# A change to a kernel

A Trainium2 kernel in raw Bass. Each change is traced through the code before it is run; then its result is given, and at the end why.

## The inputs

From the reference program:

~~~python
D_MODEL = 4096
BATCH = 1
SEQ = 256
DEPTH = 1
CHUNK = 64
WINDOW = 128
WIN_CHUNKS = WINDOW // CHUNK
ATTN_HEAD_DIM = 128
ATTN_Q_HEADS = D_MODEL // 256
ATTN_KV_HEADS = ATTN_Q_HEADS // 4
ATTN_WIDTH = ATTN_Q_HEADS * ATTN_HEAD_DIM
KV_WIDTH = ATTN_KV_HEADS * ATTN_HEAD_DIM
HGRN_HEADS = D_MODEL // 256
HGRN_EXPAND = 128
HGRN_HEAD_V = 128
HGRN_WIDTH = HGRN_HEADS * HGRN_EXPAND
HGRN_V_WIDTH = HGRN_HEADS * HGRN_HEAD_V
SPLITS = (ATTN_WIDTH, KV_WIDTH, KV_WIDTH, ATTN_WIDTH,
          HGRN_WIDTH, HGRN_WIDTH, HGRN_V_WIDTH, HGRN_V_WIDTH,
          D_MODEL, D_MODEL)
N_IN = int(sum(SPLITS))
SPLIT_POINTS = tuple(int(p) for p in np.cumsum(SPLITS)[:-1])
EPS = 1e-6
kernel_name = "hybrid_swa_sink_hgrn2_gated_merge"
_drawn_inputs = setup_inputs
def setup_inputs(seed: int = 0) -> dict:
    key = jax.random.key(seed)
    ks = jax.random.split(key, 10)
    f32 = jnp.float32
    x = jax.random.normal(ks[0], (BATCH, SEQ, D_MODEL), f32)
    norm_gain = 1.0 + 0.02 * jax.random.normal(ks[1], (DEPTH, D_MODEL), f32)
    w_in = jax.random.normal(ks[2], (DEPTH, D_MODEL, N_IN), f32) * D_MODEL ** -0.5
    attn_sinks = 0.5 * jax.random.normal(ks[3], (DEPTH, ATTN_Q_HEADS), f32)
    lb_logits = jax.random.normal(ks[4], (DEPTH + 1, HGRN_WIDTH), f32)
    hgrn_norm_gain = 1.0 + 0.02 * jax.random.normal(ks[5], (DEPTH, HGRN_V_WIDTH), f32)
    w_up_attn = jax.random.normal(ks[6], (DEPTH, ATTN_WIDTH, D_MODEL), f32) * ATTN_WIDTH ** -0.5
    w_up_hgrn = jax.random.normal(ks[7], (DEPTH, HGRN_V_WIDTH, D_MODEL), f32) * HGRN_V_WIDTH ** -0.5
    w_out = jax.random.normal(ks[8], (DEPTH, D_MODEL, D_MODEL), f32) * D_MODEL ** -0.5
    final_norm_gain = 1.0 + 0.02 * jax.random.normal(ks[9], (D_MODEL,), f32)
    return {"x": x, "norm_gain": norm_gain, "w_in": w_in, "attn_sinks": attn_sinks,
            "lb_logits": lb_logits, "hgrn_norm_gain": hgrn_norm_gain,
            "w_up_attn": w_up_attn, "w_up_hgrn": w_up_hgrn, "w_out": w_out,
            "final_norm_gain": final_norm_gain}
def setup_inputs(seed=0):
    import zlib
    import numpy as np
    out = dict(_drawn_inputs(seed))
    spreads = {}
    factors = {'norm_gain': 5.871, 'attn_sinks': 8.0, 'hgrn_norm_gain': 8.0, 'final_norm_gain': 2.81}
    for name, (base, spread) in spreads.items():
        noise = np.random.default_rng([zlib.crc32(name.encode()), seed]).standard_normal(out[name].shape)
        drawn = base * np.exp(spread * noise) if base else spread * noise
        out[name] = __import__('jax').numpy.asarray(drawn.astype(out[name].dtype))
    for name, factor in factors.items():
        out[name] = (out[name] * factor).astype(out[name].dtype)
    return out
~~~

## The kernel

This version passes the check below. Parts that the changes do not touch are left out, as marked.

~~~python
from contextlib import ExitStack
import concourse.bass as bass
from concourse import mybir
P = 128
F32 = mybir.dt.float32
F32R = mybir.dt.float32r
ALU = mybir.AluOpType
ACT = mybir.ActivationFunctionType
AX = mybir.AxisListType
AX_X = AX.X
SEQ = 256
TT = SEQ // P
D = 4096
KT = D // P
HD = 128
HEADS = 16
KVH = 4
GH = 4
GROUPS = HEADS // GH
CHUNK = 64
CHUNKS = SEQ // CHUNK
BLK = GH * HD
WID = HEADS * HD
UT = WID // P
NB = D // BLK
# ... lines 26 to 44 left out
T_ID = T_SCAN + SEQ
# ... lines 46 to 51 left out
FINAL = [0, BLK] + [D - BLK - i * 2 * BLK for i in (2, 1, 0)] + [D]
BY_DVE, BY_ACT = [0, 2, 4], [1, 3]
RING = 4
KEPT = 4
SPLIT = KT - RING - KEPT
# ... lines 57 to 59 left out
N_HG = GROUPS * 4 * KT
N_KV = N_HG + 2 * KT
N_AT = N_KV + GROUPS * 2 * KT
N_GATE = 2 * KT + 2 * UT
N_MERGE = N_AT + NB * N_GATE
LEVEL_ARGS = [22, 23, 24, 25, 26]
SUB = 32
SUBS = P // SUB
HG_TURN = {20: [0], 29: [1], 30: [2, 3], 0: [4], 8: [5, 6, 7], 9: [8, 9, 10], 10: [11, 12, 13], 11: [14, 15]}
# ... lines 69 to 74 stand in the diff
P_AT = {5: [0, 1, 2], 6: [3, 4, 5], 7: [6, 7, 8], 8: [9, 10, 11], 9: [12, 13, 14, 15]}
Y_FROM = 4
HG_STAGE = 12
HG_COPY = 16
Y_AT = [0, 2] + [GH * (j - 1) for j in range(2, NB)]
def count(base, per=0, it=0):
    def c(k=0, unit=1):
        if isinstance(it, int):
            return (base + per * it + k) // unit
        assert per % unit == 0
        return it * (per // unit) + (base + k) // unit
    return c
def build(nc, x, norm_gain, w_in, attn_sinks, lb_logits, hgrn_norm_gain, w_up_attn, w_up_hgrn,
          w_out, final_norm_gain, tables, out):
    ctx = ExitStack()
    with ctx:
        def sb(name, shape, dt=F32):
            return ctx.enter_context(nc.sbuf_tensor(name, shape, dt))
        def sem(name):
            return ctx.enter_context(nc.semaphore(name))
        raw = sb("raw", [P, RING, 2, BLK])
        w_hi = sb("w_hi", [P, RING, BLK], F32R)
        w_lo = sb("w_lo", [P, RING, BLK], F32R)
        h_hi = sb("h_hi", [P, KT, SEQ], F32R)
        h_lo = sb("h_lo", [P, KT, SEQ], F32R)
        region_base = nc.sbuf_base
        sb("branch_region", [P, 4 * UT * SEQ])
        proj_base = nc.sbuf_base
        sb("proj_region", [P, NB * GH * SEQ])
        k_att = sb("k_att", [P, GH, SEQ])
        v_att = sb("v_att", [P, TT, BLK])
        tab = sb("tab", [P, T_ALL])
        vec = sb("vec", [P, 80])
        lb = sb("lb", [P, HEADS])
        oml = sb("oml", [P, HEADS])
        sink = sb("sink", [P, HEADS])
# ... lines 111 to 116 stand in the diff
            for s in shape[1:]:
                n *= s
            return nc.alloc_sbuf_tensor_at(name, shape, dt, offset=base), base + n
        a_hi, b1 = at(region_base, "a_hi", [P, UT, SEQ], F32R)
        a_lo, b2 = at(b1, "a_lo", [P, UT, SEQ], F32R)
        b_hi, b3 = at(b2, "b_hi", [P, UT, SEQ], F32R)
# ... lines 123 to 131 left out
        osq, q = at(q, "osq", [P, TT, HD])
        msq, q = at(q, "msq", [P, 8])
        rs, q = at(q, "rs", [P, 8])
        bb, q = at(q, "bb", [P, TT, BLK])
        turn_h, q = at(q, "turn_h", [P, TT, BLK])
        land_h, q = at(q, "land_h", [P, GH, SEQ])
        assert q <= b2
# ... lines 139 to 143 left out
        sq_o, q = at(q, "sq_o", [P, BLK])
        proj, _ = at(proj_base, "proj", [P, NB, GH * SEQ])
        kept_hi, q = at(proj_base, "kept_hi", [P, KEPT, BLK], F32R)
        kept_lo, q = at(q, "kept_lo", [P, KEPT, BLK], F32R)
        sq_x, q = at(proj_base, "sq_x", [P, SQ])
        sq_v, q = at(q, "sq_v", [P, SQ])
        warm, q = at(q, "warm", [P, P])
        q = proj_base + 4 * 4 * GH * SEQ
# ... lines 152 to 166 stand in the diff
        lev = ctx.enter_context(nc.psum_tensor("lev", [P, 2 * 512], F32))
        mis = ctx.enter_context(nc.psum_tensor("mis", [P, 512], F32))
        outp = ctx.enter_context(nc.psum_tensor("outp", [P, 512], F32))
        w_landed = [sem(f"w_landed{i}") for i in range(RING)]
        hi_ready = sem("hi_ready")
        lo_ready = sem("lo_ready")
        pe_done = sem("pe_done")
        tile0_done = sem("tile0_done")
        ident_in, tab_in, vec_in, sink_in = sem("ident_in"), sem("tab_in"), sem("vec_in"), sem("sink_in")
        x_landed = [sem(f"x_landed{i}") for i in range(len(X_CUTS) - 1)]
        eps_set, warm_set = sem("eps_set"), sem("warm_set")
        xsq, xsq_v = sem("xsq"), sem("xsq_v")
        xs_sum, xs_root, xs_rs = sem("xs_sum"), sem("xs_root"), sem("xs_rs")
        x_tr, h_hi_done, h_lo_done = sem("x_tr"), sem("h_hi_done"), sem("h_lo_done")
        vec_tr, vec_ready = sem("vec_tr"), sem("vec_ready")
        lb_chain, lb_exp, lb_ready = sem("lb_chain"), sem("lb_exp"), sem("lb_ready")
        staged = sem("staged")
        f_turned, q_turned, k_turned, qa_turned = sem("f_turned"), sem("q_turned"), sem("k_turned"), sem("qa_turned")
        f_ready, q_ready, qa_ready = sem("f_ready"), sem("q_ready"), sem("qa_ready")
        silu_done, i_copied, v_copied = sem("silu_done"), sem("i_copied"), sem("v_copied")
        fg_done, kf_done, ln_done, g_done = sem("fg_done"), sem("kf_done"), sem("ln_done"), sem("g_done")
        dec_args, dec_done, dec_mul = sem("dec_args"), sem("dec_done"), sem("dec_mul")
        levels_done, cross_done, cross_copied = sem("levels_done"), sem("cross_done"), sem("cross_copied")
        ends_used, masked, att_done = sem("ends_used"), sem("masked"), sem("att_done")
        ho_done, osq_done, root_done, rs_done = sem("ho_done"), sem("osq_done"), sem("root_done"), sem("rs_done")
        bb_done, bb_turned, bb_tr, b_hi_done, b_lo_done = sem("bb_done"), sem("bb_turned"), sem("bb_tr"), sem("b_hi_done"), sem("b_lo_done")
# ... lines 193 to 199 stand in the diff
        xr_in = [sem("xr_in0"), sem("xr_in1")]
        res_done, rsq_done, gained = sem("res_done"), sem("rsq_done"), sem("gained")
        fs_sum, fs_root, fs_rs, stored = sem("fs_sum"), sem("fs_root"), sem("fs_rs"), sem("stored")
        fin_v, fin_s = sem("fin_v"), sem("fin_s")
        ident = tab[:, T_ID:T_ID + P]
# ... lines 205 to 211 left out
        def level_scores(t, i):
# ... lines 213 to 215 left out
            elif i in INNER:
                o = lev[:, t * 512 + (i - 1) * half:t * 512 + i * half]
# ... lines 218 to 224 left out
        def near_scores(t):
            return lev[:, (t + 1) * 512 - NEAR:(t + 1) * 512]
        spots = [lev[:, 0:512], lev[:, 512:1024], mis[:, :], outp[:, :]]
        def heads(slot):
            return proj[:, bass.ds(slot, 1), :].rearrange("p one (h t) -> p (one h) t", h=GH)
        def flat(slot):
            return proj[:, bass.ds(slot, 1), :].rearrange("p one n -> p (one n)")
        def rows(slot):
            return proj[:, bass.ds(slot, 1), :].rearrange("p one (t n) -> p (one t) n", t=TT)
        def hinted(engine, end, first=1):
            return nc.Fori(first, end, engines=(engine.engine,), hint_back_edge=True)
        land = heads(NB - 1)
# ... lines 237 to 240 left out
        def _(sp):
# ... lines 242 to 252 left out
            def load_first(w, col):
                def load_w(i):
# ... lines 255 to 257 left out
                    sp.dma_start(raw[:, r, :, :], w[:, 2 * i:2 * i + 2, bass.ds(col, BLK)]).then_inc(w_landed[r], 16)
# ... lines 259 to 312 left out
        def _(pe):
# ... lines 314 to 334 left out
            def hgrn_side(k, hd, slot, b, groups, turn_bb=False):
                if k == 8:
                    pe.wait_ge(dec_mul, hd(1))
                    nc.tensor.matmul(outp[:, SEQ:SEQ + P], decay[:, L_X, 0:P], decay[:, L_X, P:SEQ],
# ... lines 339 to 345 left out
                if k == 20:
# ... lines 347 to 349 left out
                    iv = rows(slot + 2)[:, :, b * HD:(b + 1) * HD]
                    nc.tensor.matmul(outp[:, 0:P], at_m[:, 0, :], iv[:, 0, :], start=True, stop=True)
                    nc.tensor.matmul(outp[:, P:SEQ], at_m[:, 1, :], iv[:, 1, :], start=True, stop=False)
                    m = nc.tensor.matmul(outp[:, P:SEQ], cross[:, :], iv[:, 0, :], start=False, stop=True)
                    m.then_inc(ho_done, 1)
                if k == 28 and turn_bb:
                    pe.wait_ge(bb_done, hd(1))
                    for t in range(TT):
                        m = nc.tensor.transpose(mis[:, t * P:(t + 1) * P], bb[:, t, b * HD:(b + 1) * HD], ident)
                    m.then_inc(bb_tr, 1)
            def attn_scores(k, hd, g):
                if k == 13:
                    pe.wait_ge(qw_done, hd(1))
# ... lines 363 to 369 stand in the diff
                    vh = v_att[:, :, bass.ds(g * HD, HD)]
# ... lines 371 to 380 stand in the diff
                    nc.tensor.matmul(mis[:, 0:P], warm[:, :], warm[:, :], start=True, stop=True)
            pe.wait_ge(warm_set, 1)
            keep_warm(WARM)
            pe.wait_ge(vec_in, 48)
            pe.wait_ge(ident_in, 16)
            nc.tensor.transpose(outp[:, 0:80], vrow[0:80, :], ident[0:80, 0:80]).then_inc(vec_tr, 1)
            def input_pair(p):
# ... lines 388 to 392 left out
                for i in range(2):
                    for t in range(TT):
                        kt = 2 * p + i
                        m = nc.tensor.transpose(spots[p % 4][:, (i * TT + t) * P:(i * TT + t + 1) * P],
                                                x_in[:, t, kt * P:(kt + 1) * P], ident)
                m.then_inc(x_tr, 1)
            def hgrn_group(n, g, hd, prev_slot, side):
                before = [(i_copied, g), (silu_done, g), (staged, g * 2 + 1), (staged, g * 2 + 2)]
                for b in range(4):
                    free = before[b] if side or b >= 2 else None
                    for k in range(KT):
                        kk = b * KT + k
                        if not side and b == 0 and k % 2 == 0:
                            pe.wait_ge(h_lo_done, k // 2 + 1)
                        step_r(n, kk, b % 2, h_hi, h_lo, k, k == KT - 1, free)
                        if side:
# ... lines 409 to 416 left out
            with hinted(pe, GROUPS, 2) as g:
                hgrn_group(count(0, 4 * KT, g), g, count(-GH, GH, g), ((g + 1) % 2) * 4, True)
            last_set = ((GROUPS - 1) % 2) * 4
            n = count(N_HG)
            before = [(i_copied, GROUPS), (silu_done, GROUPS), (staged, 2 * GROUPS + 1), (v_copied, 1)]
            for b in range(4):
                for k in range(KT):
# ... lines 424 to 426 left out
                    hgrn_side(k, lambda i, b=b: (GROUPS - 1) * GH + b + i, last_set, b, GROUPS, turn_bb=True)
# ... lines 428 to 431 left out
            def attn_blocks(n, hd, g):
                before = [(staged, g + (2 * GROUPS + 2)), (silu_done, g + (GROUPS + 1))]
                for b in range(2):
                    for k in range(KT):
                        kk = b * KT + k
# ... lines 437 to 450 stand in the diff
                    pe.wait_ge(a_lo_done, HEADS)
                    pe.wait_ge(b_lo_done, HEADS)
                for k in range(UT):
                    step_r(n, 2 * KT + k, 0, a_hi, a_lo, k, k == UT - 1, (sig_a_done, j + 1))
                for k in range(UT):
                    step_r(n, 2 * KT + UT + k, 1, b_hi, b_lo, k, k == UT - 1, (sig_b_done, j + 1))
            merge(count(N_AT), 0, True)
            with hinted(pe, NB) as j:
# ... lines 459 to 465 left out
            project(count(N_MERGE), [(ya_done, NB), (yb_part, NB)], True)
            with hinted(pe, NB // 2 - 1) as m:
                project(count(N_MERGE, 2 * KT, m), [(res_done, m * 4 - 2), (res_done, m * 4)], False)
            def last_columns(n, free):
                for k in range(SPLIT):
                    step_r(n, k, 1, h_hi, h_lo, k, False, free)
                for t in range(TT):
                    o, tok = acc[:, 1, t * BLK:(t + 1) * BLK], slice(t * P, (t + 1) * P)
# ... lines 474 to 493 left out
        def _(act):
            def round_step(n, k, fresh=False):
# ... lines 496 to 499 left out
                nc.scalar.activation(w_hi[:, k % RING, :], raw[:, (k // 2) % RING, k % 2, :], ACT.Copy).then_inc(hi_ready, 1)
            def round_last(n, k):
# ... lines 502 to 508 left out
                nc.scalar.activation(to, raw[:, (k // 2) % RING, k % 2, :], ACT.Copy).then_inc(hi_ready, 1)
# ... lines 510 to 516 left out
            def hgrn_epilogue(b, par, n_end, slot, g):
                if b == 2:
                    act.wait_ge(pe_done, n_end)
                    scaled(rows(slot + 2), par, ACT.Copy).then_inc(i_copied, 1)
# ... lines 521 to 528 left out
            def hgrn_copy(b, g, slot):
                act.wait_ge(f_turned if b == 0 else q_turned, g + 1)
                nc.scalar.activation(flat(slot + b), land_h[:, :, :].rearrange("p h t -> p (h t)"), ACT.Copy
# ... lines 532 to 540 left out
            def hgrn_side(k, hd, groups, slot, b, last=False):
                if k == 13:
                    act.wait_ge(cross_done, hd(1))
                    nc.scalar.activation(cross[:, :], outp[:, SEQ:SEQ + P], ACT.Copy).then_inc(cross_copied, 1)
                if k == 24:
                    act.wait_ge(ho_done, hd(1))
                    for t in range(TT):
                        m = nc.scalar.activation(osq[:, t, :], outp[:, t * P:(t + 1) * P], ACT.Square, scale=SCALE,
# ... lines 549 to 552 left out
                if k == 31 and last:
                    act.wait_ge(bb_tr, b + 1)
                    nc.scalar.activation(b_hi[:, bass.ds(hd(0), 1), :].rearrange("p one t -> p (one t)"), mis[:, 0:SEQ], ACT.Copy,
                                         scale=vec[:, bass.ds(hd(64), 1)]).then_inc(b_hi_done, 1)
            def b_rounded(k, hd):
                if k in B_HI_AT:
# ... lines 559 to 565 stand in the diff
                    for t in range(TT):
# ... lines 567 to 575 stand in the diff
                    nc.scalar.activation(qw[:, :], heads(qslot)[:, b, :], ACT.Copy, scale=SCALE).then_inc(qw_done, 1)
            act.dma_start(vrow[32:64, :], lb_logits.rearrange("a (c p) -> (a c) p", p=P)).then_inc(vec_in, 16)
            act.dma_start(vrow[64:80, :], hgrn_norm_gain.rearrange("a (c p) -> (a c) p", p=P)).then_inc(vec_in, 16)
            act.wait_ge(eps_set, 1)
            nc.scalar.activation(small[:, 0:1], eps_t[:, :], ACT.Sqrt)
            def x_squares(i):
# ... lines 582 to 587 left out
            def input_pair(p):
                act.wait_ge(x_tr, p + 1)
                for i in range(2):
                    kt = 2 * p + i
                    m = nc.scalar.activation(h_hi[:, kt, :], spots[p % 4][:, i * SEQ:(i + 1) * SEQ], ACT.Copy, scale=vec[:, kt:kt + 1])
# ... lines 593 to 596 left out
            def hgrn_group(n, hd, g, slot, prev_slot, side, prior=None, first=False):
                for b in range(4):
                    for k in range(KT):
# ... lines 600 to 613 left out
                        else:
                            if b == 0 and k == B_HI_AT[0] and prior is not None:
                                act.wait_ge(bb_turned, prior[1])
# ... lines 617 to 629 left out
                        if b == 0 and prior is not None:
                            b_rounded(k, prior[0])
                        if side or b == 3:
# ... lines 633 to 635 left out
            with hinted(act, GROUPS, 2) as g:
                hgrn_group(count(0, 4 * KT, g), count(-GH, GH, g), g, (g % 2) * 4, ((g + 1) % 2) * 4, True,
                           (count(-2 * GH, GH, g), g - 1))
            last_set = ((GROUPS - 1) % 2) * 4
            n = count(N_HG)
            for b in range(4):
                for k in range(KT):
                    if b == 3 and k == 28:
                        act.wait_ge(qa_ready, 1)
                    if b == 0 and k == B_HI_AT[0]:
                        act.wait_ge(bb_turned, GROUPS - 1)
                    round_step(n, b * KT + k)
                    if k == HG_STAGE:
                        if b == 0:
                            hgrn_epilogue(3, 1, n(0), last_set, GROUPS)
                        elif b == 1:
                            stage(turn_h, 0, n(KT), ACT.Copy)
                        elif b == 2:
                            act.wait_ge(pe_done, n(2 * KT))
                            scaled(v_att, 1, ACT.Copy).then_inc(v_copied, 1)
                        elif b == 3:
                            act.wait_ge(k_turned, 1)
                            stage(turn_h, 0, n(3 * KT), ACT.Copy)
                    hgrn_side(k, lambda i, b=b: (GROUPS - 1) * GH + b + i, GROUPS, last_set, b, last=True)
                    if b == 0:
                        b_rounded(k, lambda i: (GROUPS - 2) * GH + i)
                    if b < 3:
# ... lines 663 to 669 stand in the diff
                    for k in range(KT):
# ... lines 671 to 676 stand in the diff
                            scaled(rows(((g + 1) % 2) * 2 + 1), 1, ACT.Silu).then_inc(silu_done, 1)
                        if k == 7 and b == 1:
                            stage(turn_a, 0, n(KT), ACT.Copy)
                        if k == 25 and b == 1:
# ... lines 681 to 690 stand in the diff
            def merge(n, j, side):
# ... lines 692 to 697 stand in the diff
                    if side and k < 2 * KT:
                        h0 = (GROUPS - 1) * GH + k // 16
                        if k < 48:
                            attn_load(k % 16, GROUPS - 1, ((GROUPS - 1) % 2) * 2, k // 16 + 1)
# ... lines 702 to 708 stand in the diff
                    if k == 2 * KT + 3:
                        act.wait_ge(pe_done, n(2 * KT))
                        scaled(sig_b, 1, ACT.Sigmoid).then_inc(sig_b_done, 1)
            merge(count(N_AT), 0, True)
            with hinted(act, NB) as j:
                merge(count(N_AT, N_GATE, j), j, False)
            def project(n, first, a, last=False):
                for b in range(2):
                    for k in range(KT):
                        if first and b == 0 and k in Y_AT:
                            j = Y_AT.index(k)
                            act.wait_ge(y_ready, j + 1)
                            nc.scalar.activation(h_hi[:, j * GH:(j + 1) * GH, :], heads(j), ACT.Copy).then_inc(y_hi_done, 1)
                        if last and b == 1:
# ... lines 723 to 727 left out
            def squares(i):
                for t in range(TT):
                    act.wait_ge(res_done, i * 2 + (t + 1))
                    m = nc.scalar.activation(sq_o[:, :], xr[:, t, bass.ds(i * BLK, BLK)], ACT.Square,
                                             accum_out=ssq[:, t, bass.ds(i, 1)])
# ... lines 733 to 735 left out
            with hinted(act, NB // 2 - 1) as m:
                project(count(N_MERGE, 2 * KT, m), False, count(0, 2, m))
            project(count(N_MERGE, 2 * KT, NB // 2 - 1), False, count(0, 2, NB // 2 - 1), last=True)
            nc.scalar.activation(small[:, 6:7], eps_t[:, :], ACT.Sqrt)
            act.wait_ge(gained, NB - 1)
            for t in range(TT):
                act.wait_ge(res_done, (NB - 1) * 2 + t + 1)
                nc.scalar.activation(sq_o[:, :], xr[:, t, D - BLK:D], ACT.Square, accum_out=ssq[:, t, NB - 1:NB]).then_inc(rsq_done, 1)
# ... lines 744 to 746 left out
                for i in BY_ACT:
                    cols = slice(FINAL[i], FINAL[i + 1])
                    nc.scalar.activation(xr[:, t, cols], xr[:, t, cols], ACT.Copy, scale=small[:, 4 + t:5 + t]).then_inc(fin_s, 1)
        @block.vector
        def _(dve):
            def rest_step(n, k):
                dve.wait_ge(hi_ready, n(k + 1))
                nc.vector.tensor_tensor(w_lo[:, k % RING, :], raw[:, (k // 2) % RING, k % 2, :],
                                        w_hi[:, k % RING, :].bitcast(F32), ALU.subtract).then_inc(lo_ready, 1)
            def turn_part(dst, rows_sb, i):
                a, q = i // SUBS, i % SUBS
                src = rows_sb[a * SUB:(a + 1) * SUB].rearrange("p t (h q r) -> p q t h r", h=GH, q=SUBS)[:, q]
                to = dst[q * SUB:(q + 1) * SUB].rearrange("p h (t a j) -> p a t h j", t=TT, a=SUBS)[:, a]
                return nc.vector.transpose(to, src)
# ... lines 761 to 765 left out
            def rest_last(n, k):
                dve.wait_ge(hi_ready, n(k + 1))
                kept = SPLIT <= k < SPLIT + KEPT
                hi, lo = (kept_hi[:, k - SPLIT, :], kept_lo[:, k - SPLIT, :]) if kept else (w_hi[:, k % RING, :], w_lo[:, k % RING, :])
                nc.vector.tensor_tensor(lo, raw[:, (k // 2) % RING, k % 2, :], hi.bitcast(F32), ALU.subtract).then_inc(lo_ready, 1)
            def hgrn_ahead(k, hd, f_count, slot, b):
                if k == 18:
# ... lines 773 to 775 left out
                    nc.vector.tensor_scalar(fg[:, :], f, oml[:, bass.ds(hd(0), 1)], lb[:, bass.ds(hd(0), 1)], ALU.mult, ALU.add).then_inc(fg_done, 1)
# ... lines 777 to 781 left out
                if k in LEVEL_ARGS:
# ... lines 783 to 790 left out
                    last = nc.vector.tensor_tensor(dv[:, :, 1, :], gv[:, :, 1, :], mid, ALU.subtract)
                    if i == 4:
                        last.then_inc(dec_args, 1)
                if k == 28:
                    gv = g_view.rearrange("p (c t) -> p c t", t=CHUNK)
                    end = gv[:, :, CHUNK - 1:CHUNK].broadcast_to([P, CHUNKS, CHUNK])
                    nc.vector.tensor_tensor(decay[:, L_END, :].rearrange("p (c t) -> p c t", t=CHUNK), end, gv,
                                            ALU.subtract).then_inc(dec_args, 1)
            def hgrn_side(k, hd, z_count, slot, b, last=False):
                if k in range(1, 8):
# ... lines 801 to 803 left out
                    if k == 1:
                        dve.wait_ge(kf_done, hd(1))
                        dve.wait_ge(q_ready, z_count)
# ... lines 807 to 846 left out
                if k == 27:
                    dve.wait_ge(rs_done, hd(1))
                    dve.wait_ge(silu_done, z_count)
                    for t in range(TT):
                        m = nc.vector.scalar_tensor_tensor(bb[:, t, b * HD:(b + 1) * HD], outp[:, t * P:(t + 1) * P], rs[:, t:t + 1],
                                                           rows(slot + 3)[:, t, b * HD:(b + 1) * HD], ALU.mult, ALU.mult)
                    m.then_inc(bb_done, 1)
                if k == 31 and last:
                    dve.wait_ge(b_hi_done, hd(1))
                    hi = b_hi[:, bass.ds(hd(0), 1), :].rearrange("p one t -> p (one t)").bitcast(F32)
                    nc.vector.scalar_tensor_tensor(b_lo[:, bass.ds(hd(0), 1), :].rearrange("p one t -> p (one t)"), mis[:, 0:SEQ],
                                                   vec[:, bass.ds(hd(64), 1)], hi, ALU.mult, ALU.subtract).then_inc(b_lo_done, 1)
            def bb_turn(k):
                for i in B_TURN.get(k, []):
                    m = turn_part(land_h, bb, i)
                    if i == SUBS * SUBS - 1:
                        m.then_inc(bb_turned, 1)
            def b_rest(k, hd):
                if k in B_LO_AT:
                    u = B_LO_AT.index(k)
# ... lines 867 to 873 stand in the diff
                    nc.vector.tensor_tensor(s_sb[:, cuts[0]], lev[:, 0:P], tab[:, T_AM:T_AM + P], ALU.add)
                    nc.vector.tensor_tensor(s_sb[:, cuts[1]], lev[:, P:P + SEEN], tab[:, T_AM + P:T_AM + P + SEEN], ALU.add
                                            ).then_inc(s_masked, 1)
                if k == 2:
                    dve.wait_ge(s_masked, hd(1))
                    nc.vector.reduce_max(mx[:, 0:1], s_sb[:, cuts[0]], AX_X)
                    nc.vector.reduce_max(mx[:, 1:2], s_sb[:, cuts[1]], AX_X).then_inc(mx_done, 1)
                    dve.wait_ge(mx_done, hd(1))
                    nc.vector.tensor_scalar(negm[:, 0:TT], mx[:, 0:TT], sink[:, bass.ds(hd(0), 1)], -1.0, ALU.max, ALU.mult
                                            ).then_inc(negm_done, 1)
                if k == min(P_AT):
                    dve.wait_ge(p_exp, hd(1))
                if k in P_AT:
                    for i in P_AT[k]:
                        a, q = i // SUBS, i % SUBS
                        src = s_sb[a * SUB:(a + 1) * SUB].rearrange("p (i q r) -> p q i r", i=3, q=SUBS)[:, q]
                        to = p_t[q * SUB:(q + 1) * SUB].rearrange("p i (a j) -> p a i j", a=SUBS)[:, a]
                        m = nc.vector.transpose(to, src)
                    if k == max(P_AT):
                        m.then_inc(p_turned, 1)
                if k == max(P_AT) + 1:
                    nc.vector.tensor_tensor(den[:, 0:TT], rowsum[:, 0:TT], esink[:, 0:TT], ALU.add).then_inc(den_done, 1)
                    dve.wait_ge(den_done, hd(1))
                    nc.vector.reciprocal(rden[:, 0:TT], den[:, 0:TT]).then_inc(rden_done, 1)
                if k == 13:
                    dve.wait_ge(rden_done, hd(1))
# ... lines 900 to 909 stand in the diff
                                            ALU.subtract).then_inc(a_lo_done, 1)
            nc.vector.memset(warm[:, :], 0.0).then_inc(warm_set, 1)
            nc.vector.memset(eps_t[:, :], EPS).then_inc(eps_set, 1)
            dve.wait_ge(vec_tr, 1)
            nc.vector.tensor_copy(vec[:, :], outp[:, 0:80]).then_inc(vec_ready, 1)
# ... lines 915 to 921 left out
            def input_pair(p):
                dve.wait_ge(h_hi_done, p + 1)
                for i in range(2):
                    kt = 2 * p + i
                    m = nc.vector.scalar_tensor_tensor(h_lo[:, kt, :], spots[p % 4][:, i * SEQ:(i + 1) * SEQ], vec[:, kt:kt + 1],
                                                       h_hi[:, kt, :].bitcast(F32), ALU.mult, ALU.subtract)
# ... lines 928 to 932 left out
            def lower_bound(k):
                if k == 1:
# ... lines 935 to 939 left out
                    nc.vector.tensor_tensor(lbw[:, 0:16], l0, lbw[:, 32:48], ALU.subtract)
                    nc.vector.tensor_tensor(lbw[:, 16:32], l1, lbw[:, 32:48], ALU.subtract).then_inc(lb_chain, 1)
# ... lines 942 to 950 left out
            def hgrn_group(n, hd, g, slot, prev_slot, side, prior=None):
                for b in range(4):
                    for k in range(KT):
# ... lines 954 to 963 left out
                        if b == 0 and k == B_LO_AT[0] and prior is not None:
                            dve.wait_ge(b_hi_done, prior(GH))
# ... lines 966 to 995 left out
                        if b == 0 and prior is not None:
                            b_rest(k, prior)
                        if b == 3:
                            hgrn_ahead(k, lambda i: hd(GH + i), g + 1, slot, 0)
                        elif side:
# ... lines 1001 to 1003 left out
            with hinted(dve, GROUPS, 2) as g:
                hgrn_group(count(0, 4 * KT, g), count(-GH, GH, g), g, (g % 2) * 4, ((g + 1) % 2) * 4, True, count(-2 * GH, GH, g))
            last_set = ((GROUPS - 1) % 2) * 4
            n = count(N_HG)
            for b in range(4):
                for k in range(KT):
                    if b == 0 and k == B_LO_AT[0]:
                        dve.wait_ge(b_hi_done, (GROUPS - 1) * GH)
                    if k == HG_COPY + 1 and b == 1:
                        dve.wait_ge(staged, 2 * GROUPS + 1)
                    if k == min(QA_FIRST) and b == 3:
                        dve.wait_ge(staged, 2 * GROUPS + 2)
# ... lines 1016 to 1018 left out
                    if b == 3:
                        for i in QA_FIRST.get(k, []):
                            m = turn_part(heads(0), turn_h, i)
                            if i == SUBS * SUBS - 1:
                                m.then_inc(qa_ready, 1)
                    hgrn_side(k, lambda i, b=b: (GROUPS - 1) * GH + b + i, GROUPS, last_set, b, last=True)
                    if b == 0 and k < HG_COPY:
                        bb_turn(k)
                    if b == 0:
                        b_rest(k, lambda i: (GROUPS - 2) * GH + i)
                    if b < 3:
# ... lines 1030 to 1036 stand in the diff
                    for k in range(KT):
                        kk = b * KT + k
# ... lines 1039 to 1058 stand in the diff
                        y_turn(k, y_turned)
                    if k == 2 * KT + UT + 3:
                        dve.wait_ge(pe_done, n(2 * KT + UT))
                        dve.wait_ge(sig_a_done, j + 1)
                        nc.vector.tensor_tensor(flat(j), flat(j), acc[:, 0, :], ALU.mult).then_inc(ya_done, 1)
            def add_b(j, n_end):
# ... lines 1065 to 1071 left out
            def y_turn(k, done):
                if Y_FROM <= k < Y_FROM + SUBS * SUBS:
                    m = turn_part(land, y_row, k - Y_FROM)
                    if k == Y_FROM + SUBS * SUBS - 1:
                        m.then_inc(done, 1)
            merge(count(N_AT), 0, True)
            with hinted(dve, NB) as j:
                merge(count(N_AT, N_GATE, j), j, False)
            def residual(i, par, n_end):
                cols = bass.ds(i * BLK, BLK)
                for t in range(TT):
# ... lines 1083 to 1086 left out
                    nc.vector.tensor_tensor(xr[:, t, cols], xr[:, t, cols], acc[:, par, t * BLK:(t + 1) * BLK], ALU.add
# ... lines 1088 to 1093 left out
            def project(n, first, a, last=False):
                for b in range(2):
                    for k in range(KT):
                        if first and b == 0 and k in Y_AT:
                            j = Y_AT.index(k)
                            dve.wait_ge(y_hi_done, j + 1)
                            nc.vector.tensor_tensor(h_lo[:, j * GH:(j + 1) * GH, :], heads(j),
                                                    h_hi[:, j * GH:(j + 1) * GH, :].bitcast(F32), ALU.subtract).then_inc(y_lo_done, 1)
                        if first and b == 0 and k == Y_FROM:
                            dve.wait_ge(y_done, NB)
# ... lines 1104 to 1121 left out
            dve.wait_ge(xr_in[1], (NB // 2) * 32)
            dve.wait_ge(gained, NB - 1)
            last = slice(D - BLK, D)
            for t in range(TT):
                if t == 0:
                    dve.wait_ge(tile0_done, NB)
                else:
                    dve.wait_ge(pe_done, N_MERGE + NB * KT)
                nc.vector.tensor_tensor(xr[:, t, last], xr[:, t, last], acc[:, 1, t * BLK:(t + 1) * BLK], ALU.add).then_inc(res_done, 1)
                dve.wait_ge(rsq_done, (NB - 1) * 2 + t + 1)
# ... lines 1132 to 1177 left out
~~~

## The check

Each version is built for the chip and then run in the instruction-level simulator with its race detector on. The run must end, and the outputs must be finite and agree with the reference within bounds. A version can fail by a data race, a semaphore race, a deadlock, NaN or inf, wrong values, a read of memory that it has not written, or a refusal by the build. The simulator fills memory that was never written with NaN and refuses most reads of bytes that still belong to an earlier tile.

## Change 1, to the kernel above

~~~diff
--- before.py
+++ after.py
@@ -69,6 +69,9 @@
 B_TURN = {29: [0], 30: [1, 2], 31: [3], 0: [4], 8: [5, 6, 7], 9: [8, 9, 10], 10: [11, 12, 13], 11: [14, 15]}
 B_HI_AT = [14, 15, 16, 17]
 B_LO_AT = [28, 29, 30, 31]
+AA_TURN = {29: [0], 30: [1, 2], 31: [3], 0: [4, 5], 1: [6], 3: [7, 8], 4: [9, 10], 10: [11], 11: [12, 13], 12: [14, 15]}
+A_HI_AT = {14: [0], 17: [1, 2], 18: [3]}
+A_LO_AT = {26: [0], 27: [1], 28: [2], 30: [3]}
 FIRST_TURN = {17: [0, 1], **{k: [k - 16] for k in range(18, KT)}}
 QA_FIRST = {14: [0], 16: [1], 18: [2, 3], 20: [4, 5], 21: [6, 7], 22: [8, 9], 23: [10, 11], 24: [12, 13], 25: [14, 15]}
 QA_AT = {10: [0, 1], 11: [2, 3], 12: [4, 5], 14: [6, 7], 15: [8], 16: [9, 10], 17: [11], 19: [12, 13], 20: [14, 15]}
@@ -111,6 +114,12 @@
         ssq = sb("ssq", [P, TT, NB])
         small = sb("small", [P, 16])
         sums = sb("sums", [P, TT, SQ_N])
+        mx = sb("mx", [P, 8])
+        negm = sb("negm", [P, 8])
+        rowsum = sb("rowsum", [P, 8])
+        esink = sb("esink", [P, 8])
+        den = sb("den", [P, 8])
+        rden = sb("rden", [P, 8])
         eps_t = sb("eps_t", [P, 1])
         def at(base, name, shape, dt=F32):
             n = 4
@@ -152,15 +161,9 @@
         s_sb, q = at(q, "s_sb", [P, P + SEQ])
         p_t, q = at(q, "p_t", [P, 3, P])
         qw, q = at(q, "qw", [P, SEQ])
-        aa, q = at(q, "aa", [P, TT, HD])
-        mx, q = at(q, "mx", [P, 8])
-        negm, q = at(q, "negm", [P, 8])
-        rowsum, q = at(q, "rowsum", [P, 8])
-        esink, q = at(q, "esink", [P, 8])
-        den, q = at(q, "den", [P, 8])
-        rden, q = at(q, "rden", [P, 8])
+        aa, q = at(q, "aa", [P, TT, BLK])
         turn_a, q = at(q, "turn_a", [P, TT, BLK])
-        assert q <= proj_base + 4 * NB * GH * SEQ
+        assert q <= proj_base + 4 * (NB - 1) * GH * SEQ
         sig_b = k_att[:, :, :].rearrange("p h t -> p (h t)").rearrange("p (t n) -> p t n", t=TT)
         y_row = v_att
         acc = ctx.enter_context(nc.psum_tensor("acc", [P, 2, 2 * BLK], F32))
@@ -193,7 +196,7 @@
         qw_done, score_done, s_masked, mx_done, negm_done = sem("qw_done"), sem("score_done"), sem("s_masked"), sem("mx_done"), sem("negm_done")
         unseen_zero = sem("unseen_zero")
         p_exp, den_done, rden_done = sem("p_exp"), sem("den_done"), sem("rden_done")
-        p_turned, pv_done, aa_done, aa_tr, a_hi_done, a_lo_done = sem("p_turned"), sem("pv_done"), sem("aa_done"), sem("aa_tr"), sem("a_hi_done"), sem("a_lo_done")
+        p_turned, pv_done, aa_done, aa_turned, aa_tr, a_hi_done, a_lo_done = sem("p_turned"), sem("pv_done"), sem("aa_done"), sem("aa_turned"), sem("aa_tr"), sem("a_hi_done"), sem("a_lo_done")
         sig_a_done, sig_b_done, ya_done, yb_part, y_done = sem("sig_a_done"), sem("sig_b_done"), sem("ya_done"), sem("yb_part"), sem("y_done")
         y_turned, y_ready = sem("y_turned"), sem("y_ready")
         y_hi_done, y_lo_done = sem("y_hi_done"), sem("y_lo_done")
@@ -363,7 +366,7 @@
                     keys = k_att[:, bass.ds(g, 1), :].rearrange("p one t -> p (one t)")
                     nc.tensor.matmul(lev[:, 0:P], qw[:, 0:P], keys[:, 0:P], start=True, stop=True)
                     nc.tensor.matmul(lev[:, P:P + SEEN], qw[:, P:SEQ], keys[:, SEQ - SEEN:], start=True, stop=True).then_inc(score_done, 1)
-            def attn_side(k, hd, g):
+            def attn_side(k, hd, g, u=None):
                 if k == 9:
                     pe.wait_ge(p_turned, hd(1))
                     pe.wait_ge(v_copied, 1)
@@ -371,10 +374,10 @@
                     nc.tensor.matmul(outp[:, 0:P], p_t[:, 0, :], vh[:, 0, :], start=True, stop=True)
                     nc.tensor.matmul(outp[:, P:SEQ], p_t[:, 1, :], vh[:, 0, :], start=True, stop=False)
                     nc.tensor.matmul(outp[:, P:SEQ], p_t[:, 2, :], vh[:, 1, :], start=False, stop=True).then_inc(pv_done, 1)
-                if k == 12:
+                if k == 12 and u is not None:
                     pe.wait_ge(aa_done, hd(1))
                     for t in range(TT):
-                        m = nc.tensor.transpose(lev[:, 512 + t * P:512 + (t + 1) * P], aa[:, t, :], ident)
+                        m = nc.tensor.transpose(lev[:, 512 + t * P:512 + (t + 1) * P], aa[:, t, u * HD:(u + 1) * HD], ident)
                     m.then_inc(aa_tr, 1)
             def keep_warm(times):
                 for _ in range(times):
@@ -437,14 +440,15 @@
                         step_r(n, kk, b % 2, h_hi, h_lo, k, k == KT - 1, before[b])
                         attn_side(k % 16, lambda i, u=kk // 16: hd(u + i), g)
                         attn_scores(k % 16, lambda i, u=kk // 16: hd(u + 1 + i), g if kk < 48 else g + 1)
-            with hinted(pe, GROUPS) as g:
+            attn_blocks(count(N_KV, 2 * KT, 1), count(-GH, GH, 1), 0)
+            with hinted(pe, GROUPS, 2) as g:
                 attn_blocks(count(N_KV, 2 * KT, g), count(-GH, GH, g), g - 1)
             def merge(n, j, side):
                 before = [(staged, 3 * GROUPS + 1), (silu_done, 2 * GROUPS)] if side else [(ya_done, j), (yb_part, j)]
                 for k in range(2 * KT):
                     step_r(n, k, k // KT, h_hi, h_lo, k % KT, k % KT == KT - 1, before[k // KT])
                     if side:
-                        attn_side(k % 16, lambda i, u=k // 16: (GROUPS - 1) * GH + u + i, GROUPS - 1)
+                        attn_side(k % 16, lambda i, u=k // 16: (GROUPS - 1) * GH + u + i, GROUPS - 1, k // 16)
                         if k < 48:
                             attn_scores(k % 16, lambda i, u=k // 16: (GROUPS - 1) * GH + u + 1 + i, GROUPS - 1)
                 if side:
@@ -559,7 +563,7 @@
                     u = B_HI_AT.index(k)
                     nc.scalar.activation(b_hi[:, bass.ds(hd(u), 1), :].rearrange("p one t -> p (one t)"), land_h[:, u, :], ACT.Copy,
                                          scale=vec[:, bass.ds(hd(u + 64), 1)]).then_inc(b_hi_done, 1)
-            def attn_side(k, hd):
+            def attn_side(k, hd, u=None):
                 if k == 4:
                     act.wait_ge(negm_done, hd(1))
                     cuts = (slice(0, P), slice(P + SEQ - SEEN, P + SEQ))
@@ -567,9 +571,13 @@
                         nc.scalar.activation(s_sb[:, cuts[t]], s_sb[:, cuts[t]], ACT.Exp, bias=negm[:, t:t + 1],
                                              accum_out=rowsum[:, t:t + 1])
                     nc.scalar.activation(esink[:, 0:TT], negm[:, 0:TT], ACT.Exp, bias=sink[:, bass.ds(hd(0), 1)]).then_inc(p_exp, 1)
-                if k == 15:
-                    act.wait_ge(aa_tr, hd(1))
+                if k == 15 and u is not None:
+                    act.wait_ge(aa_tr, u + 1)
                     nc.scalar.activation(a_hi[:, bass.ds(hd(0), 1), :].rearrange("p one t -> p (one t)"), lev[:, 512:512 + SEQ], ACT.Copy
+                                         ).then_inc(a_hi_done, 1)
+            def a_rounded(k, hd):
+                for u in A_HI_AT.get(k, []):
+                    nc.scalar.activation(a_hi[:, bass.ds(hd(u), 1), :].rearrange("p one t -> p (one t)"), land[:, u, :], ACT.Copy
                                          ).then_inc(a_hi_done, 1)
             def attn_load(k, g, qslot, b):
                 if k == 12:
@@ -663,7 +671,7 @@
                         hgrn_ahead(k, lambda i, b=b: (GROUPS - 1) * GH + b + 1 + i)
                     elif k >= 16:
                         attn_load(k % 16, 0, 0, 0)
-            with hinted(act, GROUPS) as g:
+            def attn_blocks(g, prior=None):
                 n = count(N_KV, 2 * KT, g)
                 hd = count(-GH, GH, g)
                 for b in range(2):
@@ -671,6 +679,8 @@
                         kk = b * KT + k
                         if k % 16 == 12:
                             act.wait_ge(qa_ready, g if kk < 48 else g + 1)
+                        if b == 0 and k == min(A_HI_AT) and prior is not None:
+                            act.wait_ge(aa_turned, g - 1)
                         round_step(n, kk)
                         if k == 7 and b == 0:
                             act.wait_ge(pe_done, n(0))
@@ -681,10 +691,15 @@
                             act.wait_ge(qa_turned, g)
                             nc.scalar.activation(flat((g % 2) * 2), flat(NB - 1), ACT.Copy).then_inc(qa_ready, 1)
                         attn_side(k % 16, lambda i, u=kk // 16: hd(u + i))
+                        if b == 0 and prior is not None:
+                            a_rounded(k, prior)
                         if kk < 48:
                             attn_load(k % 16, g - 1, ((g + 1) % 2) * 2, kk // 16 + 1)
                         else:
                             attn_load(k % 16, g, (g % 2) * 2, 0)
+            attn_blocks(1)
+            with hinted(act, GROUPS, 2) as g:
+                attn_blocks(g, count(-2 * GH, GH, g))
             def y_copy(j):
                 act.wait_ge(y_turned, j + 1)
                 nc.scalar.activation(flat(j), flat(NB - 1), ACT.Copy).then_inc(y_ready, 1)
@@ -692,6 +707,8 @@
                 for k in range(N_GATE):
                     if side and k == 12:
                         act.wait_ge(qa_ready, GROUPS)
+                    if side and k == min(A_HI_AT):
+                        act.wait_ge(aa_turned, GROUPS - 1)
                     round_step(n, k)
                     if not side and k == Y_FROM + SUBS * SUBS + 1:
                         y_copy(j - 1)
@@ -702,7 +719,9 @@
                         if k == 7:
                             act.wait_ge(pe_done, n(0))
                             scaled(rows(((GROUPS - 1) % 2) * 2 + 1), 1, ACT.Silu).then_inc(silu_done, 1)
-                        attn_side(k % 16, lambda i: h0 + i)
+                        attn_side(k % 16, lambda i: h0 + i, k // 16)
+                    if side and k < KT:
+                        a_rounded(k, lambda i: (GROUPS - 2) * GH + i)
                     if k == KT + 8:
                         act.wait_ge(pe_done, n(KT))
                         scaled(rows(j), 0, ACT.Sigmoid).then_inc(sig_a_done, 1)
@@ -867,7 +886,17 @@
                     hi = b_hi[:, bass.ds(hd(u), 1), :].rearrange("p one t -> p (one t)").bitcast(F32)
                     nc.vector.scalar_tensor_tensor(b_lo[:, bass.ds(hd(u), 1), :].rearrange("p one t -> p (one t)"), land_h[:, u, :],
                                                    vec[:, bass.ds(hd(u + 64), 1)], hi, ALU.mult, ALU.subtract).then_inc(b_lo_done, 1)
-            def attn_side(k, hd, z_count, zslot, b):
+            def aa_turn(k):
+                for i in AA_TURN.get(k, []):
+                    m = turn_part(land, aa, i)
+                    if i == SUBS * SUBS - 1:
+                        m.then_inc(aa_turned, 1)
+            def a_rest(k, hd):
+                for u in A_LO_AT.get(k, []):
+                    hi = a_hi[:, bass.ds(hd(u), 1), :].rearrange("p one t -> p (one t)").bitcast(F32)
+                    nc.vector.tensor_tensor(a_lo[:, bass.ds(hd(u), 1), :].rearrange("p one t -> p (one t)"), land[:, u, :], hi,
+                                            ALU.subtract).then_inc(a_lo_done, 1)
+            def attn_side(k, hd, z_count, zslot, b, last=False):
                 cuts = (slice(0, P), slice(P + SEQ - SEEN, P + SEQ))
                 if k == 1:
                     dve.wait_ge(score_done, hd(1))
@@ -900,10 +929,10 @@
                     dve.wait_ge(pv_done, hd(1))
                     dve.wait_ge(silu_done, z_count)
                     for t in range(TT):
-                        m = nc.vector.scalar_tensor_tensor(aa[:, t, :], outp[:, t * P:(t + 1) * P], rden[:, t:t + 1],
+                        m = nc.vector.scalar_tensor_tensor(aa[:, t, b * HD:(b + 1) * HD], outp[:, t * P:(t + 1) * P], rden[:, t:t + 1],
                                                            rows(zslot)[:, t, b * HD:(b + 1) * HD], ALU.mult, ALU.mult)
                     m.then_inc(aa_done, 1)
-                if k == 15:
+                if k == 15 and last:
                     dve.wait_ge(a_hi_done, hd(1))
                     hi = a_hi[:, bass.ds(hd(0), 1), :].rearrange("p one t -> p (one t)").bitcast(F32)
                     nc.vector.tensor_tensor(a_lo[:, bass.ds(hd(0), 1), :].rearrange("p one t -> p (one t)"), lev[:, 512:512 + SEQ], hi,
@@ -1030,7 +1059,7 @@
                         hgrn_ahead(k, lambda i, b=b: (GROUPS - 1) * GH + b + 1 + i, GROUPS, last_set, b + 1)
             nc.vector.memset(s_sb[:, P:P + SEQ - SEEN], 0.0).then_inc(unseen_zero, 1)
             dve.wait_ge(unseen_zero, 1)
-            with hinted(dve, GROUPS) as g:
+            def attn_blocks(g, prior=None):
                 n = count(N_KV, 2 * KT, g)
                 hd = count(-GH, GH, g)
                 for b in range(2):
@@ -1039,20 +1068,42 @@
                         if b == 1 and k == min(QA_AT):
                             dve.wait_ge(staged, g + (2 * GROUPS + 2))
                             dve.wait_ge(qa_ready, g)
+                        if b == 1 and k == min(k for k in AA_TURN if k > 16):
+                            dve.wait_ge(qa_ready, g + 1)
+                            dve.wait_ge(aa_done, hd(GH))
+                        if b == 0 and k == 14 and prior is not None:
+                            dve.wait_ge(aa_turned, g - 1)
+                        if b == 0 and k == min(A_LO_AT) and prior is not None:
+                            dve.wait_ge(a_hi_done, prior(GH))
                         rest_step(n, kk)
+                        if b == 1 and k > 16 or b == 0 and k < 16 and prior is not None:
+                            aa_turn(k)
+                        if b == 0 and prior is not None:
+                            a_rest(k, prior)
                         attn_side(k % 16, lambda i, u=kk // 16: hd(u + i), g + GROUPS, ((g + 1) % 2) * 2 + 1, kk // 16)
                         for i in QA_AT.get(k, []) if b == 1 else []:
                             m = turn_part(land, turn_a, i)
                             if i == SUBS * SUBS - 1:
                                 m.then_inc(qa_turned, 1)
+            attn_blocks(1)
+            with hinted(dve, GROUPS, 2) as g:
+                attn_blocks(g, count(-2 * GH, GH, g))
             def merge(n, j, side):
                 for k in range(N_GATE):
                     if not side and k == Y_FROM:
                         dve.wait_ge(y_done, j)
+                    if side and k == 14:
+                        dve.wait_ge(aa_turned, GROUPS - 1)
+                    if side and k == min(A_LO_AT):
+                        dve.wait_ge(a_hi_done, (GROUPS - 1) * GH)
                     rest_step(n, k)
+                    if side and k < 16:
+                        aa_turn(k)
+                    if side and k < KT:
+                        a_rest(k, lambda i: (GROUPS - 2) * GH + i)
                     if side and k < 2 * KT:
                         zs = ((GROUPS - 1) % 2) * 2 + 1
-                        attn_side(k % 16, lambda i: (GROUPS - 1) * GH + k // 16 + i, 2 * GROUPS, zs, k // 16)
+                        attn_side(k % 16, lambda i: (GROUPS - 1) * GH + k // 16 + i, 2 * GROUPS, zs, k // 16, last=True)
                     if k == 3 and not side:
                         add_b(j - 1, n(0))
                     if not side:
~~~

### Trace

1. Hunks in order.
 - Tables: `AA_TURN`, `A_HI_AT`, `A_LO_AT` are added, giving k positions for 16 block transposes, four roundings and four rests.
 - `mx`, `negm`, `rowsum`, `esink`, `den`, `rden` become allocations of their own, 6 × 32 = 192 bytes per partition.
 - `aa` grows from `[P, TT, HD]` to `[P, TT, BLK]`; the assert now stops before slot NB-1.
 - Semaphore `aa_turned` is new.
 - PE: `attn_side` transposes `aa` into `lev[:, 512:768]` only where `u` is given. Its first block is peeled off the loop, and `merge` passes `u`.
 - ACT: the `k == 15` rounding is kept only for `merge`; `a_rounded` reads `land`. `attn_blocks` becomes a function with a peeled first call, and `merge` gets waits on `aa_turned`.
 - DVE: `aa_turn` and `a_rest` are new, `attn_side` writes a column block of `aa`, `attn_blocks` becomes a function with new waits, and `merge` likewise.

2. Space of the overlaid region. It starts at `proj_base + 4 * 4 * GH * SEQ`, which is slot 4; one slot is 1024 floats. `s_sb` takes 384, `p_t` 384, `qw` 256, `aa` 1024 and `turn_a` 1024, in all 3072 floats, or three slots. The end equals `proj_base + 4 * 7 * 1024`, so `assert q <= proj_base + 4 * (NB - 1) * GH * SEQ` holds with equality, and slot 7 (`land`) is free of overlap. The whole SBUF total cannot be formed because `T_ALL` is left out; the growth is 192 bytes.

3. Legality of the new transposes. `turn_part(land, aa, i)` has one SBUF input of `[P, TT, BLK]`, the same shape as `turn_a`, and writes 32-partition blocks of `land`. Partitions move only through dim 0 slices, which fits the SBUF page of the Trainium skill. `a_rest` has two SBUF inputs, both starting at partition 0, so no quadrant mismatch arises.

4. Who writes what each `aa_turn` piece reads? The source is `rows_sb[a * SUB:(a + 1) * SUB].rearrange("p t (h q r) -> p q t h r", h=GH, ...)[:, q]`. Index h is kept whole, so every piece, i = 0 included, reads columns of all four heads. Every piece therefore needs head 3 of the group in `aa`.

5. When are the heads written? `attn_side(k % 16, ..., kk // 16)` writes `aa[:, t, b * HD:(b + 1) * HD]` inside `if k == 13:`, where the body starts with waits on `rden_done`, `pv_done` and `silu_done`, and ends with `m.then_inc(aa_done, 1)`. With kk = b * 32 + k, the writes fall as follows.
 - Head 0: kk = 13, so b = 0, k = 13.
 - Head 1: kk = 29, so b = 0, k = 29.
 - Head 2: kk = 45, so b = 1, k = 13.
 - Head 3: kk = 61, so b = 1, k = 29.

6. The new wait on DVE is `if b == 1 and k == min(k for k in AA_TURN if k > 16):`. The keys above 16 are 29, 30 and 31, so the minimum is 29. There stand `dve.wait_ge(qa_ready, g + 1)` and `dve.wait_ge(aa_done, hd(GH))`. In block g = 1, `hd = count(-GH, GH, 1)`, so `hd(4) = -4 + 4 + 4 = 4`.

7. Order inside the iteration b = 1, k = 29 on DVE: the two waits, then `rest_step(n, kk)`, then `aa_turn(k)`, then `attn_side(k % 16, ...)` with k % 16 = 13 and u = 3. The increment that would bring `aa_done` to 4 comes from this last call, behind the wait on the same queue.

8. Value of `aa_done` at the wait: heads 0, 1 and 2 have given 3. Can something else increment it? The name appears in three uses: the `then_inc` in DVE's `attn_side`, the PE wait at `k == 12 and u is not None`, and this new wait. The only other call of DVE's `attn_side` is in `merge`, later on the same queue. The count stays at 3 and the wait asks for 4.

9. Could the instruction have been issued earlier in a way that lets it pass? VectorE's queue is strict FIFO in the Trainium skill, "TensorE: Matmul & The Clock Gate", and a wait in front stops everything behind it. Raw engine code keeps program order, so DVE halts for good in the peeled `attn_blocks(1)`.

10. Is the other wait there satisfiable? `qa_ready` gets 1 from the `QA_FIRST` transposes, then one per block from ACT at `if k == 25 and b == 1:` after `qa_turned >= g`. DVE issues the last `QA_AT` piece at k = 20, so ACT can make it 2 in block 1. That wait clears, and only the `aa_done` one remains.

11. What the rest does then. ACT may go on until its hi pieces need ring slots that PE frees; PE needs `lo_ready`, which DVE's `rest_step` at kk = 61 would give. PE stops in block 1, ACT stops after it, and the sync queue stops loading. Nothing feeds DVE.

12. Remaining places, briefly. Reuse of `land`: `QA_AT` pieces at b = 1, k = 10 come after DVE's own `a_hi_done >= prior(GH)` at k = 26 of b = 0, so ACT's reads are over. `act.wait_ge(aa_turned, g - 1)` at k = 14 precedes the first read in `a_rounded`. For g = 2, `prior(GH)` is -8 + 8 + 4 = 4, and `a_hi` columns 0 to 3 match it. `merge` asks `a_lo_done` for 16, which is 12 from `a_rest` plus 4 from the kept path.

13. Peeled blocks on PE: `attn_blocks(count(N_KV, 2 * KT, 1), count(-GH, GH, 1), 0)` and the loop from 2 with `hinted(pe, GROUPS, 2)` cover g = 1, 2, 3 as before, and the integer form of `count` gives matching values. No earlier stop shows before kk = 61 of block 1.

14. Weighing. The self-wait in steps 5 to 8 holds on every schedule and is met in the first attention block, before any new read of `land`. The space equality and the `land` reuse close. The expected outcome is that the run does not end: DVE waits for an increment that it would itself issue a few instructions later.

Verdict before the run: it deadlocks (chance of passing: 3 in 100).

### Result

The version deadlocked.

~~~text
DeadlockException: Deadlock detected!
simulate(): machine quiescent with 41 timeline(s) still parked — deadlock:
  core 0 I-13370: parked on SemWait { wait: SyncWait { sync_type: semaphore, id: 106, ant_name: Some("pe_done"), wait_mode: sem_ge_reg, wait_value: None, wait_reg: Some("Activation_tmp_13367") }, receive_overhead_ns: 8 }
  core 0 I-18565: parked on SemWait { wait: SyncWait { sync_type: semaphore, id: 175, ant_name: Some("aa_done"), wait_mode: sem_ge_imm, wait_value: Some(4), wait_reg: None }, receive_overhead_ns: 11 }
  core 0 I-20620: parked on SemWait { wait: SyncWait { sync_type: semaphore, id: 96, ant_name: Some("barrier_Pool_Activation_PE_DVE_SP_gather"), wait_mode: sem_ge_imm, wait_value: Some(4), wait_reg: None }, receive_overhead_ns: 8 }
  core 0 I-20683: parked on SemWait { wait: SyncWait { sync_type: semaphore, id: 105, ant_name: Some("lo_ready"), wait_mode: sem_ge_reg, wait_value: None, wait_reg: Some("SP_tmp_722") }, receive_overhead_ns: 0 }
  core 0 I-6844: parked on SemWait { wait: SyncWait { sync_type: semaphore, id: 105, ant_name: Some("lo_ready"), wait_mode: sem_ge_imm, wait_value: Some(702), wait_reg: None }, receive_overhead_ns: 29 }
[cut]
~~~

## Trying a fix

Steps 6 to 8 found it: I-18565, parked on `aa_done` for 4, is DVE's own wait in block 1; the `lo_ready` and `pe_done` waits follow. Wait and turns belong behind `attn_side`; the `aa_turned` waits also move ahead of the next `aa` overwrite at 13.

~~~diff
--- before.py
+++ after.py
@@ -1071,15 +1071,16 @@
                         if b == 1 and k == min(k for k in AA_TURN if k > 16):
                             dve.wait_ge(qa_ready, g + 1)
-                            dve.wait_ge(aa_done, hd(GH))
-                        if b == 0 and k == 14 and prior is not None:
+                        if b == 0 and k == 13 and prior is not None:
                             dve.wait_ge(aa_turned, g - 1)
                         if b == 0 and k == min(A_LO_AT) and prior is not None:
                             dve.wait_ge(a_hi_done, prior(GH))
                         rest_step(n, kk)
-                        if b == 1 and k > 16 or b == 0 and k < 16 and prior is not None:
-                            aa_turn(k)
                         if b == 0 and prior is not None:
                             a_rest(k, prior)
                         attn_side(k % 16, lambda i, u=kk // 16: hd(u + i), g + GROUPS, ((g + 1) % 2) * 2 + 1, kk // 16)
+                        if b == 1 and k == min(k for k in AA_TURN if k > 16):
+                            dve.wait_ge(aa_done, hd(GH))
+                        if b == 1 and k > 16 or b == 0 and k < 16 and prior is not None:
+                            aa_turn(k)
                         for i in QA_AT.get(k, []) if b == 1 else []:
                             m = turn_part(land, turn_a, i)
@@ -1093,5 +1094,5 @@
                     if not side and k == Y_FROM:
                         dve.wait_ge(y_done, j)
-                    if side and k == 14:
+                    if side and k == 13:
                         dve.wait_ge(aa_turned, GROUPS - 1)
                     if side and k == min(A_LO_AT):
~~~

Head 3 is now issued before the wait, so `aa_done` reaches 4g and piece 0 reads four finished heads. Piece 15 stands at k = 12, so the `aa_turned` wait at 13 can clear. In `merge`, DVE's `a_hi_done` wait for 13 at k = 15 clears only after ACT's k = 18, which needs PE step 14, already fed. The remaining risk is a race on `land`, `outp` or left-out overlays that the stop hid. Chance of passing: 77 in 100.

The patched version passed the check.

The run confirms that the patch cures the deadlock: the wait now follows head 3's `attn_side`, and the pieces follow the wait. No part of the change is given up. The `aa_turned` waits moved to k = 13 were not tested alone, so the run does not show whether they were needed. The forecast's "needs PE step 14" likely rests on left-out ring lines. The patched version was not run on a chip.

## Why change 1 failed

The deciding rule is that a wait cannot be met by an increment that stands behind it on the same in-order queue. Before the change, `aa` held one head and only the tensor engine waited on `aa_done`, so the vector engine never waited for its own later write. The wait itself is needed, since every piece reads all four heads and queue order alone does not make a vector-engine read of a fresh vector-engine write safe. A chip would hang too, because the wait is in the program; not run there.

The trace in hindsight. The forecast was right; steps 5 to 8 decided it. The result bears out step 13's claim that nothing stops before kk = 61: N_KV is 576, one block of 64 makes 640, and 640 + 62 is the parked `lo_ready` count. Step 11's account of the stopped queues agrees with the parked waits, though it rests partly on left-out ring code. Step 10's clearing of `qa_ready` fits as well, since the vector engine is parked on `aa_done`. The trace named no second fault, and the run of the patched version showed none. Step 12 did not check the reuse of `aa`: head 0 of the next group is written at k = 13, one iteration after the last pieces are read. The patched version puts the `aa_turned` waits in front of that write, which has no part in this deadlock.

To carry over. When an engine waits for a count that its own queue also raises, write out at which iteration, and at which point inside it, the last increment that the wait needs is issued. If that increment stands after the wait on the same queue, the engine blocks itself.
